# A change to a kernel

A Trainium2 kernel in raw Bass. Each change is traced through the code before it is run; then its result is given, and at the end why.

## The inputs

From the reference program:

~~~python
D_MODEL = 1024
BATCH = 1
SEQ = 1024
DEPTH = 1
CHUNK = 64
CONV_DIM = 512
CONV_WIDTH = 31
SB_HEADS = 8
SB_HEAD_DIM = 64
SB_DIM = SB_HEADS * SB_HEAD_DIM
Q_BLOCK = 128
N_BRANCH = 2
PEER_HEADS = 8
PEER_KEY_DIM = 256
PEER_HALF = PEER_KEY_DIM // 2
N_KEYS = 128
N_EXPERTS = N_KEYS * N_KEYS
PEER_TOPK = 16
TOKEN_BLOCK = 128
LN_EPS = 1e-5
DEEPNORM_ALPHA = (2.0 * DEPTH) ** 0.25
DEEPNORM_BETA = (8.0 * DEPTH) ** -0.25
COL_CONV = 0
COL_Q = COL_CONV + 2 * CONV_DIM
COL_K = COL_Q + SB_DIM
COL_V = COL_K + SB_DIM
COL_GATE = COL_V + SB_DIM
IN_COLS = COL_GATE + N_BRANCH * D_MODEL
kernel_name = "hybrid_conv_stickbreak_peer_deepnorm"
_drawn_inputs = setup_inputs
def setup_inputs(seed: int = 0) -> dict:
    key = jax.random.key(seed)
    ks = jax.random.split(key, 24)
    L, D = DEPTH, D_MODEL
    f32 = jnp.float32
    nrm = lambda k, shape, s: jax.random.normal(k, shape, f32) * s
    x = jax.random.normal(ks[0], (BATCH, SEQ, D), f32)
    w_in = nrm(ks[1], (L, D, IN_COLS), D ** -0.5)
    col_scale = jnp.ones((IN_COLS,), f32).at[COL_V:COL_GATE].set(DEEPNORM_BETA)
    w_in = w_in * col_scale
    b_in = nrm(ks[2], (L, IN_COLS), 0.02)
    conv_w_dw = nrm(ks[3], (L, CONV_WIDTH, CONV_DIM), CONV_WIDTH ** -0.5)
    conv_b_dw = nrm(ks[4], (L, CONV_DIM), 0.02)
    conv_ln_g = 1.0 + nrm(ks[5], (L, CONV_DIM), 0.02)
    conv_ln_b = nrm(ks[6], (L, CONV_DIM), 0.02)
    conv_w_pw2 = nrm(ks[7], (L, CONV_DIM, D), DEEPNORM_BETA * CONV_DIM ** -0.5)
    conv_b_pw2 = nrm(ks[8], (L, D), 0.02)
    sb_w_o = nrm(ks[9], (L, SB_DIM, D), DEEPNORM_BETA * SB_DIM ** -0.5)
    w_out = nrm(ks[10], (L, D, D), DEEPNORM_BETA * D ** -0.5)
    b_out = nrm(ks[11], (L, D), 0.02)
    ln1_g = 1.0 + nrm(ks[12], (L, D), 0.02)
    ln1_b = nrm(ks[13], (L, D), 0.02)
    peer_w_q = nrm(ks[14], (L, D, PEER_HEADS * PEER_KEY_DIM), D ** -0.5)
    peer_keys_1 = nrm(ks[15], (L, PEER_HEADS, N_KEYS, PEER_HALF), PEER_HALF ** -0.5)
    peer_keys_2 = nrm(ks[16], (L, PEER_HEADS, N_KEYS, PEER_HALF), PEER_HALF ** -0.5)
    peer_u = nrm(ks[17], (L, N_EXPERTS, D), D ** -0.5)
    peer_v = nrm(ks[18], (L, N_EXPERTS, D), DEEPNORM_BETA)
    ln2_g = 1.0 + nrm(ks[19], (L, D), 0.02)
    ln2_b = nrm(ks[20], (L, D), 0.02)
    return {"x": x, "w_in": w_in, "b_in": b_in,
            "conv_w_dw": conv_w_dw, "conv_b_dw": conv_b_dw,
            "conv_ln_g": conv_ln_g, "conv_ln_b": conv_ln_b,
            "conv_w_pw2": conv_w_pw2, "conv_b_pw2": conv_b_pw2,
            "sb_w_o": sb_w_o, "w_out": w_out, "b_out": b_out,
            "ln1_g": ln1_g, "ln1_b": ln1_b,
            "peer_w_q": peer_w_q, "peer_keys_1": peer_keys_1, "peer_keys_2": peer_keys_2,
            "peer_u": peer_u, "peer_v": peer_v,
            "ln2_g": ln2_g, "ln2_b": ln2_b}
def setup_inputs(seed=0):
    import zlib
    import numpy as np
    out = dict(_drawn_inputs(seed))
    spreads = {}
    factors = {'b_in': 3.204,
     'conv_b_dw': 3.484,
     'conv_ln_g': 4.199,
     'conv_ln_b': 4.323,
     'conv_b_pw2': 2.834,
     'ln2_g': 2.836,
     'ln2_b': 2.949}
    for name, (base, spread) in spreads.items():
        noise = np.random.default_rng([zlib.crc32(name.encode()), seed]).standard_normal(out[name].shape)
        drawn = base * np.exp(spread * noise) if base else spread * noise
        out[name] = __import__('jax').numpy.asarray(drawn.astype(out[name].dtype))
    for name, factor in factors.items():
        out[name] = (out[name] * factor).astype(out[name].dtype)
    return out
~~~

## The kernel

This version passes the check below. Parts that the changes do not touch are left out, as marked.

~~~python
import math
from contextlib import ExitStack
import concourse.bass as bass
from concourse import mybir
F32 = mybir.dt.float32
F32R = mybir.dt.float32r
BF16 = mybir.dt.bfloat16
U32 = mybir.dt.uint32
ALU = mybir.AluOpType
ACT = mybir.ActivationFunctionType
AX_X = mybir.AxisListType.X
P = 128
D = 1024
S = 1024
KD = D // P
NB = S // P
HALF = 512
CONV = 512
CC = CONV // P
TAPS = 31
PAD = TAPS - 1
HEADS = 8
DH = 64
PAIRS = HEADS // 2
# ... lines 25 to 31 left out
DIAGS = 4
START = 1
KB = 256
C_A, C_G, C_Q, C_K = 0, CC, 2 * CC, 3 * CC
C_GA, C_GB, C_PW = 4 * CC, 4 * CC + KD, 4 * CC + 2 * KD
C_CB = 4 * CC + 3 * KD
C_LG, C_LB = C_CB + CC, C_CB + 2 * CC
C_CW = C_CB + 3 * CC
N_COLS = C_CW + CC * TAPS
class Steps:
    def __init__(self, eng, sem, base=0, started=None):
        self.eng, self.sem, self.base, self.n, self.started = eng, sem, base, 0, started
    def link(self, ins):
        ins.then_inc(self.sem, 1)
        self.n += 1
        if self.started is None:
# ... lines 48 to 50 left out
def wait_alone(eng, sem, value, started):
    value = eng.snap(value)
    eng.wait_ge(started, 1)
    eng.wait_ge(sem, value)
def attention_units():
    return [(Q, kb, hd) for Q in range(S // HALF) for kb in range(4 * Q + 3, -1, -1) for hd in range(2)]
# ... lines 57 to 66 left out
def build(nc, xT_d, x_d, w_proj_d, w_v_d, w_mix_d, w_out_d, w_q_d, keys_d, uv_d, cols_d, bv_d,
          b_out_d, ln1_g_d, ln1_b_d, ln2_g_d, ln2_b_d, out_d):
    ctx = ExitStack()
    with ctx:
        def sem(name):
            return ctx.enter_context(nc.semaphore(name))
        LOW, HIGH = 128, 205
        def overlay(name, first, last, dt):
            with ExitStack() as below:
                if first:
                    below.enter_context(nc.sbuf_tensor(name + "_below", [P, first * KB], F32))
# ... lines 78 to 85 stand in the diff
            n = math.prod(shape)
            arena, first = (arena_low, 0) if kib < LOW else (arena_high, LOW)
            flat = arena[:, int((kib - first) * KB):int((kib - first) * KB) + n]
            if len(shape) == 1:
                return flat
            if len(shape) == 2:
                return flat.rearrange("p (a b) -> p a b", b=shape[1])
            return flat.rearrange("p (a b c) -> p a b c", b=shape[1], c=shape[2])
        xT = at(160, KD, S)
        mixT = at(0, NB, KD, P)
# ... lines 96 to 119 stand in the diff
        acc = at(20, 2, 2, HALF)
        mean_w = at(28, P)
        bv_row = at(28.5, HALF)
        one_row = at(30.5, P)
        tri = at(31, P)
        neg_ones = at(31.5, P)
        w_out = at(64, KD, D)
        b_out_bc = at(96, D)
        mix_blk = at(100, KD, P)
        x_in = at(104, D)
        ln1_g_bc = at(36, D)
        ln1_b_bc = at(40, D)
        keysT = at(197, PH, 2, NKEY)
        x1T = at(32, KD, P)
        ln2_g_bc = at(36, D)
        ln2_b_bc = at(40, D)
        pre2 = at(44, D)
# ... lines 137 to 140 left out
        x1_blk = at(53, D)
        q_nat = at(63, 2 * P)
        gates = at(57, NB, PH * TOPK)
        w_q = at(64, PH, KD, 2 * P)
        ring = at(128, RING, 2 * D)
# ... lines 146 to 148 left out
        def small(name, shape, dt=F32):
            return ctx.enter_context(nc.sbuf_tensor(name, [P] + shape, dt))
        cols = small("cols", [N_COLS])
        q_bias8 = small("q_bias8", [CC])
# ... lines 153 to 173 left out
        ps = ctx.enter_context(nc.psum_tensor("ps", [P, 8, HALF], F32))
        ps_flat = ps[:, :, :].rearrange("p a b -> p (a b)")
        xT_in = [sem(f"xT_in{k}") for k in range(KD)]
        cols_in = sem("cols_in")
        w_in = [sem(f"w_in{j}") for j in range(4)]
        wv_in = sem("wv_in")
        bv_in = sem("bv_in")
        proj_done = sem("proj_done")
        psum_read = [sem(f"psum_read{j}") for j in range(4)]
        v_done = sem("v_done")
# ... lines 184 to 186 left out
        conv_done = sem("conv_done")
        pad_ready = sem("pad_ready")
        consts = sem("consts")
# ... lines 190 to 209 left out
        sp_done = sem("sp_done")
        sp_masked = sem("sp_masked")
        acc_done = sem("acc_done")
        suffix_done = sem("suffix_done")
        att_done = sem("att_done")
        att_masked = sem("att_masked")
        av_done = sem("av_done")
        out_read = sem("out_read")
        wmix_in = [sem(f"wmix_in{j}") for j in range(2)]
# ... lines 219 to 231 stand in the diff
        pre_read = sem("pre_read")
        ln1_step = sem("ln1_step")
        var1_ready = sem("var1_ready")
        std1_ready = sem("std1_ready")
        x1_ready = sem("x1_ready")
        wq_in = sem("wq_in")
        wq0_in = sem("wq0_in")
        wq_rest_in = sem("wq_rest_in")
        keys_in = sem("keys_in")
# ... lines 241 to 270 left out
        def _(sp_eng):
            sp_eng.dma_start(w_ring[:, 0, :, :].rearrange("p a b -> p (a b)"), w_proj_d[0, :, :]).then_inc(w_in[0], 16)
            for k in range(KD):
                sp_eng.dma_start(xT[:, k, :], xT_d[:, k, :]).then_inc(xT_in[k], 16)
            sp_eng.dma_start(cols[:, :], cols_d).then_inc(cols_in, 16)
            for j in range(1, 4):
                sp_eng.dma_start(w_ring[:, j, :, :].rearrange("p a b -> p (a b)"), w_proj_d[j, :, :]).then_inc(w_in[j], 16)
            sp_eng.dma_start(w_v, w_v_d).then_inc(wv_in, 16)
            sp_eng.dma_start(bv_row[0:1, :], bv_d).then_inc(bv_in, 16)
            sp_eng.dma_start(keysT.rearrange("p a b c -> p (a b c)"), keys_d).then_inc(keys_in, 16)
            with sp_eng.Fori(1, 4) as it:
                for j in range(4):
# ... lines 283 to 300 stand in the diff
            sp_eng.dma_start(ln1_b_bc, ln1_b_d.partition_broadcast(P)).then_inc(rows_in, 16)
            sp_eng.dma_start(w_q[:, PH - 1, :, :], w_q_d[:, 0, :, :]).then_inc(wq_in, 16)
            sp_eng.dma_start(w_q[:, PH - 2, :, :], w_q_d[:, PH - 2, :, :]).then_inc(wq_rest_in, 16)
            with sp_eng.Fori(0, PH - 1) as h:
                sp_eng.wait_ge(q_psum, h + 1)
                sp_eng.dma_start(w_q[:, PH - 1, :, :], w_q_d[:, h + 1, :, :]).then_inc(wq_in, 16)
                sp_eng.wait_ge(x1_ready, START + h + 1)
                sp_eng.dma_start(x_in, x_d[bass.ds((h + 1) * P, P), :]).then_inc(x_loaded, 16)
            sp_eng.wait_ge(wout_done, START + NB)
# ... lines 310 to 312 left out
            sp_eng.wait_ge(x1_ready, START + NB)
# ... lines 314 to 317 left out
            with sp_eng.Fori(0, NB) as b:
                sp_eng.wait_ge(out_ready, b + 1)
                sp_eng.dma_start(out_d[bass.ds(b * P, P), :], pre2).then_inc(stored, 16)
            sp_eng.wait_ge(stored, 16 * START + 16 * NB)
        @block.gpsimd
        def _(pool):
            for s in (psum_read + expert_used + mixed +
                      [pre_read, wout_done, conv_done, att_done, sp_done, suffix_done, av_done, acc_done, out_read, z_done, x1_ready, q_ready,
                       qT_ready, score_ready, y_read, idx_ready, idx_copied, x1T_psum]):
                pool.sem_inc(s, START)
            pool.sem_inc(stored, 16 * START)
            pool.memset(conv_in[:, 0:PAD], 0.0).then_inc(pad_ready, 1)
            pool.memset(mean_w, 1.0 / CONV).then_inc(consts, 1)
            pool.memset(one_row[0:1, :], 1.0).then_inc(consts, 1)
            pool.memset(neg_ones, -1.0).then_inc(consts, 1)
            pool.memset(zeros[:, :], 0.0).then_inc(consts, 1)
            pool.memset(tri, -1.0).then_inc(pool_step, 1)
            pool.iota(iota_i[:, :], pattern=[[1, TOPK]], base=0, channel_multiplier=0).then_inc(consts, 1)
# ... lines 336 to 342 stand in the diff
                order = sorted([(u, 0) for u in DIAG_NO] + [(u + 1.5, 1) for u in DIAG_NO])
                for key, what in order:
                    u = int(key) if what == 0 else int(key - 1.5)
                    Q, kb, hd = UNITS[u]
                    c0 = kb * P - Q * HALF
                    if what == 0:
                        wait_alone(pool, sp_done, START + p * NU + u + 1, consts)
                        tile, signal = sp[:, u % 3, c0:c0 + P], sp_masked
                    else:
                        wait_alone(pool, att_done, START + p * NU + u + 1, consts)
# ... lines 353 to 357 left out
            pool.affine_select(out=ident, in_=ident, compare_op=ALU.not_equal, fill=1.0, base=0,
                               pattern=[[-1, P]], channel_multiplier=1).then_inc(consts, 1)
            with pool.Fori(0, NB * PH) as t:
                wait_alone(pool, idx_ready, START + t + 1, consts)
                for s in range(TOPK):
                    if s % RING == 0:
                        pool.tensor_copy(idx_now[:, s:s + RING],
                                         idx_f[:, s:s + RING]).then_inc(idx_copied, 1)
                        wait_alone(pool, idx_copied, START + t * 2 + (s // RING + 1), consts)
                    wait_alone(pool, expert_used[s % RING], START + t * 2 + s // RING, consts)
                    pool.indirect_dma_start(
                        out=ring[:, s % RING, :], out_offset=None, in_=uv_d,
                        in_offset=bass.IndirectOffsetOnAxis(ap=idx_now[:, s:s + 1], axis=0),
                    ).then_inc(gathered[s % RING], 16)
        @block.tensor
        def _(pe):
# ... lines 374 to 388 stand in the diff
            def value_block(b):
                j = b % 4
                if b >= 4:
# ... lines 392 to 399 stand in the diff
            value_block(0)
            value_block(1)
            pe.wait_ge(conv_done, START + CC)
            for h in range(2):
                for c in range(CC):
                    last = nc.tensor.matmul(ps[:, 4 + h, :], mean_w, conv[:, c, h * HALF:(h + 1) * HALF],
                                            start=(c == 0), stop=(c == CC - 1))
            last.then_inc(mean_done, 1)
            value_block(2)
            value_block(3)
            for c in range(CC):
                pe.wait_ge(squared, c + 1)
                for h in range(2):
                    last = nc.tensor.matmul(ps[:, 6 + h, :], mean_w, conv_sq[:, c, h * HALF:(h + 1) * HALF],
                                            start=(c == 0), stop=(c == CC - 1))
            last.then_inc(var_done, 1)
            for b in range(4, NB):
                value_block(b)
            pe.wait_ge(centred, CC)
            pe.wait_ge(std_done, 1)
            for j in range(4):
                pe.wait_ge(psum_read[j], START + 6)
            def score_mm(p, u):
# ... lines 423 to 425 left out
                nc.tensor.matmul(ps[:, z_bank(u), c0:HALF], k_pair[:, kb * P:(kb + 1) * P],
                                 q_pair[:, hd, Q * HALF + c0:(Q + 1) * HALF],
                                 start=True, stop=True, skip_group_check=True).then_inc(z_done, 1)
            def suffix_mm(p, u):
# ... lines 430 to 437 left out
                first = kb == 4 * Q + 3
                last = nc.tensor.matmul(ps[:, z_bank(u), c0:HALF], tri, sp[:, u % 3, c0:HALF],
                                        start=False, stop=True, skip_group_check=True)
                if not first:
                    pe.wait_ge(acc_done, START + p * N_ACC + ACC_NO[u - 2] + 1)
                    last = nc.tensor.matmul(ps[:, z_bank(u), old:HALF], neg_ones, acc[:, hd, (kb + 1) % 2, old:HALF],
                                            start=False, stop=True, skip_group_check=True)
                last.then_inc(suffix_done, 1)
            def value_mm(p, u):
                Q, kb, hd = UNITS[u]
                c0 = max(0, kb * P - Q * HALF)
                first = kb == 4 * Q + 3
# ... lines 450 to 453 left out
                if first and hd == 0:
                    pe.wait_ge(out_read, START + p * 2)
                r = slice(hd * DH, (hd + 1) * DH)
                nc.tensor.matmul(ps[r, 4 + Q, c0:HALF], v_pair[:, kb, hd * DH:(hd + 1) * DH],
                                 att[:, u % 3, c0:HALF],
                                 start=first, stop=(kb == 0), skip_group_check=True).then_inc(av_done, 1)
            with pe.Fori(0, PAIRS) as p:
# ... lines 461 to 471 left out
            pe.wait_ge(swish_done, CC)
            pe.wait_ge(out_read, START + PAIRS * 2)
            with pe.Fori(0, KD // 2) as i:
                for j in range(2):
                    pe.wait_ge(wmix_in[j], (i + 1) * 16)
                    for h in range(2):
                        cs = slice(h * HALF, (h + 1) * HALF)
                        pe.wait_ge(mixed[h], START + i * 2 + j)
                        for g in range(2):
# ... lines 481 to 498 stand in the diff
                if k0 == 0:
                    wait_alone(pe, blk_staged, b + 1, consts)
                    pe.wait_ge(pre_read, START + b)
                for k in range(k0, k1):
                    for h in range(2):
                        last = nc.tensor.matmul(ps[:, 6 + h, :], mix_blk[:, k, :],
                                                w_out[:, k, h * HALF:(h + 1) * HALF],
                                                start=(k == 0), stop=(k == KD - 1))
                if k1 == KD:
                    last.then_inc(wout_done, 1)
            def transposes(b):
                pe.wait_ge(x1_staged, b + 1)
                for k in range(KD):
                    last = nc.tensor.transpose(ps_flat[:, k * P:(k + 1) * P], x1_blk[:, k * P:(k + 1) * P], ident)
                last.then_inc(x1T_psum, 1)
            def queries(r, place):
                pe.wait_ge(q_ready, START + r)
                for k in range(KD):
                    last = nc.tensor.matmul(ps[:, 2, 0:2 * P], x1T[:, k, :], w_q[:, place, k, :],
                                            start=(k == 0), stop=(k == KD - 1))
                last.then_inc(q_psum, 1)
            def query_transposes(r):
                pe.wait_ge(q_ready, START + r + 1)
                pe.wait_ge(qT_ready, START + r)
                for half in range(2):
                    last = nc.tensor.transpose(ps[:, 2, (2 + half) * P:(3 + half) * P],
                                               q_nat[:, half * P:(half + 1) * P], ident)
                last.then_inc(qT_psum, 1)
            def scores(r, h):
                pe.wait_ge(qT_ready, START + r + 1)
                pe.wait_ge(score_ready, START + r)
                for half in range(2):
                    last = nc.tensor.matmul(ps[:, 3, half * P:(half + 1) * P], q_sb[:, half, :],
                                            keysT[:, h, half, :], start=True, stop=True)
                last.then_inc(score_psum, 1)
            def experts(t, g):
                for s in range(2 * g, 2 * g + 2):
                    pe.wait_ge(diag_ready, t * TOPK + s + 1)
                    for h in range(2):
                        last = nc.tensor.matmul(ps[:, 4 + h, :], diag[:, s % DIAGS, :],
                                                ring[:, s % RING, D + h * HALF:D + (h + 1) * HALF],
                                                start=False, stop=False, skip_group_check=True)
                    last.then_inc(expert_used[s % RING], 1)
            def clear_y(b):
                pe.wait_ge(y_read, START + b)
                for h in range(2):
                    nc.tensor.matmul(ps[:, 4 + h, :], zeros[:, 0:P], zeros[:, :], start=True, stop=True,
                                     skip_group_check=True)
            def experts_and_retrieval(t, r, h, place, b5=None):
                for g in range(TOPK // 2):
                    if r is not None and g == 0:
                        queries(r, place)
                    if r is not None and g == 1:
                        query_transposes(r)
                    if r is not None and g == 2:
                        scores(r, h)
                    if b5 is not None and 1 <= g <= 4:
                        wout_mm(b5, 2 * g - 2, 2 * g)
# ... lines 557 to 565 stand in the diff
            pe.wait_ge(wq_in, 16)
            transposes(0)
            pe.wait_ge(x1T_ready, 1)
            queries(0, PH - 1)
            query_transposes(0)
            scores(0, 0)
            clear_y(0)
            with pe.Fori(0, PH - 1) as h:
                wait_alone(pe, wq_in, 16 * h + 32, consts)
# ... lines 575 to 580 left out
            with pe.Fori(1, NB - 1) as b:
                clear_y(b)
                with pe.Fori(0, PH - 1) as h:
                    experts_and_retrieval(b * PH + h, b * PH + h + 1, h + 1, h + 1)
                transposes(b + 1)
                wait_alone(pe, x1T_ready, b + 2, consts)
                experts_and_retrieval(b * PH + (PH - 1), b * PH + PH, 0, 0)
            clear_y(NB - 1)
            with pe.Fori(0, PH - 1) as h:
                experts_and_retrieval(h + (NB - 1) * PH, h + ((NB - 1) * PH + 1), h + 1, h + 1)
            experts_and_retrieval(NB * PH - 1, None, None, None)
        @block.scalar
        def _(act):
# ... lines 594 to 611 stand in the diff
            for c in range(CC):
                act.wait_ge(centred, c + 1)
                nc.scalar.activation(conv_sq[:, c, :], conv[:, c, :], ACT.Square).then_inc(squared, 1)
            for b in range(4):
                value_out(b)
            act.wait_ge(var_done, 1)
            nc.scalar.activation(rstd_row, ps_flat[:, 6 * HALF:8 * HALF], ACT.Sqrt,
                                 bias=eps_col[:, :]).then_inc(std_done, 1)
            for c in range(CC):
# ... lines 621 to 623 left out
            for b in range(4, NB):
                value_out(b)
            def soft_log(p, u):
# ... lines 627 to 630 left out
                nc.scalar.activation(el[:, u % 4, c0:HALF], ps[:, z_bank(u), c0:HALF], ACT.Abs).then_inc(abs_done, 1)
# ... lines 632 to 635 left out
            def weights(p, u):
# ... lines 637 to 640 left out
                nc.scalar.activation(att[:, u % 3, c0:HALF], ps[:, z_bank(u), c0:HALF], ACT.Exp).then_inc(att_done, 1)
            def evacuate(p, Q, last_unit):
                act.wait_ge(av_done, START + p * NU + last_unit + 1)
                nc.scalar.activation(attT[:, p, Q * HALF:(Q + 1) * HALF], ps[:, 4 + Q, :], ACT.Copy).then_inc(out_read, 1)
            act.preload_act_table_set("natural_log_exp_and_others")
            with act.Fori(0, PAIRS) as p:
                soft_log(p, 0)
                soft_log(p, 1)
                for t in range(NU):
                    if t + 2 < NU:
                        soft_log(p, t + 2)
                    weights(p, t)
# ... lines 653 to 664 stand in the diff
                    act.wait_ge(mixed[h], START + m)
                    wait_alone(act, gates_done, m * 2 + h + 1, cols_in)
                    for g in range(2):
                        nc.scalar.activation(gate_tmp[:, h, g, :], ps[:, 4 * h + g, :], ACT.Sigmoid,
# ... lines 669 to 677 stand in the diff
            with act.Fori(0, KD // 2 - 1) as i:
                for j in range(2):
                    sigmoids(i * 2 + j)
                    wait_alone(act, wmix_in[j], i * 16 + 32, cols_in)
                    for g in range(2):
                        round_w(j, g)
            for m in range(KD - 2, KD):
                sigmoids(m)
            def stage_mix(b):
                wait_alone(act, wout_done, START + b, cols_in)
                nc.scalar.activation(mix_blk.rearrange("p a b -> p (a b)"), x1[:, b, :],
                                     ACT.Copy).then_inc(blk_staged, 1)
# ... lines 690 to 692 left out
            def x1_stage(b):
                act.wait_ge(x1T_psum, START + b)
                nc.scalar.activation(x1_blk, x1[:, b, :], ACT.Copy).then_inc(x1_staged, 1)
            def x1T_out(b):
                act.wait_ge(x1T_psum, START + b + 1)
                nc.scalar.activation(x1T.rearrange("p a b -> p (a b)"), ps_flat[:, 0:D], ACT.Copy).then_inc(x1T_ready, 1)
            def q_out(r):
                act.wait_ge(q_psum, r + 1)
                nc.scalar.activation(q_nat, ps[:, 2, 0:2 * P], ACT.Copy).then_inc(q_ready, 1)
            def qT_out(r):
                act.wait_ge(qT_psum, r + 1)
                nc.scalar.activation(q_sb.rearrange("p a b -> p (a b)"), ps[:, 2, 2 * P:4 * P], ACT.Copy).then_inc(qT_ready, 1)
            def score_out(r):
                act.wait_ge(score_psum, r + 1)
                act.wait_ge(idx_ready, START + r)
                nc.scalar.activation(score.rearrange("p a b -> p (a b)"), ps[:, 3, 0:2 * NKEY],
                                     ACT.Copy).then_inc(score_ready, 1)
# ... lines 710 to 712 left out
            def expert_weights(t, g, steps):
# ... lines 714 to 716 left out
                for s in (s0, s0 + 1):
                    last = nc.scalar.activation(wcol[:, s:s + 1], gcol[:, s:s + 1], ACT.Copy,
                                                scale=gates_flat[:, bass.ds(t * TOPK + s, 1)])
                steps.link(last)
                for s in (s0, s0 + 1):
                    f = s - DIAGS
                    act.wait_ge(expert_used[f % RING], START + t * 2 + (f // RING + 1 if f >= 0 else 0))
                    nc.scalar.activation(diag[:, s % DIAGS, :], ident, ACT.Copy,
# ... lines 725 to 728 left out
            def experts_and_retrieval(t, r, b5=None):
                steps = Steps(act, gelu_step, t * TOPK)
                if b5 is not None:
                    stage_mix(b5)
                for g in range(TOPK // 2):
                    if r is not None and g == 7:
                        soft_exp(r)
                    expert_weights(t, g, steps)
                    if r is not None and g == 0:
                        q_out(r)
                    if r is not None and g == 1:
# ... lines 740 to 742 left out
                if b5 is not None:
                    std1(b5)
            act.wait_ge(consts, 7)
# ... lines 746 to 756 left out
            with act.Fori(0, PH - 1) as h:
                act.wait_ge(gates_ready, h + 1)
                experts_and_retrieval(h, h + 1, h + 1)
            act.wait_ge(x1_ready, START + NB)
# ... lines 761 to 765 left out
            with act.Fori(1, NB - 1) as b:
                with act.Fori(0, PH - 1) as h:
# ... lines 768 to 774 left out
            with act.Fori(0, PH - 1) as h:
                act.wait_ge(gates_ready, h + ((NB - 1) * PH + 1))
                experts_and_retrieval(h + (NB - 1) * PH, h + ((NB - 1) * PH + 1))
            act.wait_ge(gates_ready, NB * PH)
            experts_and_retrieval(NB * PH - 1, None)
            finish_std(NB - 1)
        @block.vector
        def _(dve):
# ... lines 783 to 788 stand in the diff
                dve.wait_ge(conv_done, START + c)
                nc.vector.scalar_tensor_tensor(
                    out=conv_in[:, PAD:PAD + S], in0=ps_flat[:, 0:2 * HALF], scalar=cols[:, bass.ds(c + C_A, 1)],
                    in1=glu_gate, op0=ALU.add, op1=ALU.mult).then_inc(psum_read[0], 1)
                dve.wait_ge(psum_read[0], START + c + 1)
                steps = Steps(dve, conv_step, c * PAD)
                steps.link(nc.vector.tensor_scalar(conv[:, c, :], conv_in[:, 0:S],
                                                   cols[:, bass.ds(c * TAPS + C_CW, 1)],
                                                   cols[:, bass.ds(c + C_CB, 1)], ALU.mult, ALU.add))
                for k in range(1, TAPS):
                    ins = nc.vector.scalar_tensor_tensor(
                        out=conv[:, c, :], in0=conv_in[:, k:k + S], scalar=cols[:, bass.ds(c * TAPS + (C_CW + k), 1)],
# ... lines 801 to 803 left out
                ins.then_inc(conv_done, 1)
                assert steps.n == PAD
            dve.wait_ge(conv_done, START + CC)
            dve.wait_ge(mean_done, 1)
            for c in range(CC):
                nc.vector.tensor_tensor(conv[:, c, :], conv[:, c, :], ps_flat[:, 4 * HALF:6 * HALF],
                                        ALU.subtract).then_inc(centred, 1)
            dve.wait_ge(std_done, 1)
            nc.vector.reciprocal(rstd_row, rstd_row).then_inc(rstd_done, 1)
            dve.wait_ge(rstd_done, 1)
            dve.wait_ge(centred, CC)
            for c in range(CC):
                nc.vector.tensor_tensor(conv[:, c, :], conv[:, c, :], rstd_row, ALU.mult).then_inc(normed, 1)
            dve.wait_ge(normed, CC)
            def softplus(p, u):
# ... lines 819 to 823 left out
                nc.vector.scalar_tensor_tensor(out=sp[:, u % 3, c0:HALF], in0=ps[:, z_bank(u), c0:HALF], scalar=0.0,
                                               in1=el[:, u % 4, c0:HALF], op0=ALU.max, op1=ALU.add).then_inc(sp_done, 1)
            def accumulate(p, u):
# ... lines 827 to 832 left out
                first = kb == 4 * Q + 3
# ... lines 834 to 838 left out
                if not first:
# ... lines 840 to 843 left out
            dve.wait_ge(psum_read[3], START + 6)
            dve.wait_ge(q_zeroed, 2)
            with dve.Fori(0, PAIRS) as p:
                dve.wait_ge(z_done, START + p * NU)
                nc.vector.tensor_copy(k_pair, kT[:, p, :])
                for hd in range(2):
                    r = slice(hd * DH, (hd + 1) * DH)
                    last = nc.vector.tensor_copy(q_pair[r, hd, :], qT[r, p, :])
                last.then_inc(k_staged, 1)
                dve.wait_ge(av_done, START + p * NU)
                nc.vector.tensor_copy(v_pair, v_sb[:, :, bass.ds(p * P, P)]).then_inc(v_staged, 1)
                softplus(p, 0)
                for t in range(NU):
# ... lines 857 to 872 stand in the diff
                    dve.wait_ge(sigs_ready, m * 4 + 2 * h + 2)
                    dve.wait_ge(branch_done, m * 2 + h + 1)
                    nc.vector.scalar_tensor_tensor(out=gate_tmp[:, h, 0, :], in0=ps[:, 4 * h + 2, :],
                                                   scalar=cols[:, bass.ds(m + C_PW, 1)], in1=gate_tmp[:, h, 0, :],
                                                   op0=ALU.add, op1=ALU.mult)
                    nc.vector.tensor_tensor(gate_tmp[:, h, 1, :], ps[:, 4 * h + 3, :], gate_tmp[:, h, 1, :],
                                            ALU.mult).then_inc(mix_step, 1)
                    dve.wait_ge(mix_step, m * 2 + h + 1)
                    nc.vector.tensor_tensor(mixT[:, h * CC:(h + 1) * CC, m, :],
                                            gate_tmp[:, h, 0, :].rearrange("p (b t) -> p b t", t=P),
# ... lines 883 to 891 stand in the diff
                for j in range(2):
                    mix(i * 2 + j)
                    for g in range(2):
                        split_w(j, g, i * 2 + (j + 2))
            for m in range(KD - 2, KD):
                mix(m)
            def layer_norm(tile, steps, var_ready, std_ready, turn, g_bc, b_bc, out):
                for h in range(2):
                    last = nc.vector.bn_stats(stats[:, h, :], tile[:, h * HALF:(h + 1) * HALF])
                steps.link(last)
# ... lines 902 to 904 left out
                steps.link(nc.vector.tensor_scalar(tile, tile, mv[:, 0:1], rstd[:, 0:1], ALU.subtract, ALU.mult))
                steps.link(nc.vector.tensor_tensor(tile, tile, g_bc, ALU.mult))
                return nc.vector.tensor_tensor(out, tile, b_bc, ALU.add)
            def x1_block(b):
                steps = Steps(dve, ln1_step, b * 5, consts)
# ... lines 910 to 918 left out
            dve.wait_ge(consts, 6)
# ... lines 920 to 928 left out
            def topk_pairs(steps, r):
# ... lines 930 to 938 left out
                nc.vector.tensor_scalar(soft, top_s[:, :], top_s[:, 0:1], None, ALU.subtract).then_inc(shifted, 1)
            def expert_index(steps, r):
# ... lines 941 to 949 left out
                wait_alone(dve, idx_copied, START + r * 2, consts)
# ... lines 951 to 957 left out
            def dots(b, t, g):
                for s in range(2 * g, 2 * g + 2):
                    dve.wait_ge(gathered[s % RING], (t * 2 + (s // RING + 1)) * 16)
                    last = nc.vector.scalar_tensor_tensor(
                        out=ring[:, s % RING, 0:D], in0=x1[:, b, :], scalar=1.0, in1=ring[:, s % RING, 0:D],
                        op0=ALU.mult, op1=ALU.mult, accum_out=hcol[:, s:s + 1])
                last.then_inc(dots_done, 1)
            def finish(b):
                steps = Steps(dve, ln2_step, b * 4, consts)
# ... lines 967 to 975 left out
            def experts_and_retrieval(b, t, r, b5=None):
                steps = Steps(dve, topk_step, r * TOPK_STEPS, consts)
                for g in range(TOPK // 2):
                    dots(b, t, g)
                    if g == 2:
                        wait_alone(dve, score_ready, START + r + 1, consts)
# ... lines 982 to 990 left out
                if b5 is not None:
# ... lines 992 to 1003 left out
            with dve.Fori(0, PH - 1) as h:
                experts_and_retrieval(0, h, h + 1, h + 1)
            dve.wait_ge(x1_ready, START + NB)
# ... lines 1007 to 1009 left out
            with dve.Fori(1, NB - 1) as b:
                with dve.Fori(0, PH) as h:
                    experts_and_retrieval(b, b * PH + h, b * PH + h + 1)
                finish(b)
            with dve.Fori(0, PH - 1) as h:
                experts_and_retrieval(NB - 1, h + (NB - 1) * PH, h + ((NB - 1) * PH + 1))
            for g in range(TOPK // 2):
                dots(NB - 1, NB * PH - 1, g)
            finish(NB - 1)
def kernel(x, w_in, b_in, conv_w_dw, conv_b_dw, conv_ln_g, conv_ln_b, conv_w_pw2, conv_b_pw2, sb_w_o,
           w_out, b_out, ln1_g, ln1_b, peer_w_q, peer_keys_1, peer_keys_2, peer_u, peer_v, ln2_g, ln2_b):
# ... lines 1021 to 1025 left out
    x2, wi, bi = arr(x), arr(w_in), arr(b_in)
# ... lines 1027 to 1034 left out
    for c in range(CC):
        order += [c * P, CONV + c * P, col_q + c * P, col_k + c * P]
    taps = arr(conv_w_dw).T.reshape(CC, P, TAPS).transpose(1, 0, 2).reshape(P, CC * TAPS)
    data = {
        "xT": ktile(x2.T),
        "x": x2,
        "w_proj": np.stack([slab(wi, c) for c in order]),
        "w_v": ktile(wi[:, col_v:col_g]),
        "w_mix": np.stack([np.concatenate([slab(wi, col_g + m * P), slab(wi, col_g + D + m * P),
                                           slab(arr(conv_w_pw2), m * P), slab(arr(sb_w_o), m * P)], axis=1)
                           for m in range(KD)]),
        "w_out": ktile(arr(w_out)),
# ... lines 1047 to 1060 left out
    out = nc.dram_tensor("out_dram", (S, D), F32, kind="ExternalOutput").ap()
    build(nc, *aps, out)
    r = run_bass_kernel_spmd(nc, [arrays], core_ids=[0])
    return r.results[0]["out_dram"].reshape(1, S, D)
~~~

## The check

Each version is built for the chip and then run in the instruction-level simulator with its race detector on. The run must end, and the outputs must be finite and agree with the reference within bounds. A version can fail by a data race, a semaphore race, a deadlock, NaN or inf, wrong values, a read of memory that it has not written, or a refusal by the build. The simulator fills memory that was never written with NaN and refuses most reads of bytes that still belong to an earlier tile.

## Change 1, to the kernel above

~~~diff
--- before.py
+++ after.py
@@ -78,8 +78,9 @@
                 return below.enter_context(nc.sbuf_tensor(name, [P, (last - first) * KB], dt))
         arena_low = overlay("arena_low", 0, LOW, F32)
         arena_high = overlay("arena_high", LOW, HIGH, F32)
-        x_hi_bytes = overlay("x_hi_bytes", 32, 64, F32R)
-        w_bytes = overlay("w_bytes", 112, 152, F32R)
+        x_hi_bytes = overlay("x_hi_bytes", 64, 96, F32R)
+        w_bytes = overlay("w_bytes", 112, 160, F32R)
+        w1_hi_bytes = overlay("w1_hi_bytes", 4, 20, F32R)
         x_lo_bytes = overlay("x_lo_bytes", 160, 192, F32R)
         ctx.enter_context(nc.sbuf_tensor("arenas", [P, HIGH * KB], F32))
         def at(kib, *shape):
@@ -96,24 +97,33 @@
         x1 = at(0, NB, D)
         qT = at(32, PAIRS, S)
         kT = at(48, PAIRS, S)
-        v_sb = at(64, NB, HALF)
-        gate_tmp = at(152, 2, 2, HALF)
-        w_v = at(80, KD, HALF)
-        attT = at(80, PAIRS, S)
+        v_sb = at(128, NB, HALF)
+        gate_tmp = at(48, 2, 2, HALF)
+        w_v = at(112, KD, HALF)
+        attT = qT
         conv = at(96, CC, S)
-        conv_in = at(112, S + PAD)
-        conv_sq = at(112, CC, S)
+        conv_in = at(20, S + PAD)
+        conv_sq = at(4, CC, S)
         k_pair = at(112, S)
         q_pair = at(120, 2, S)
         v_pair = at(116, NB, P)
-        w_ring = at(129, 4, KD, P)
-        w_mix = at(128, 2, 3 * D)
+        w_ring = at(128, 4, KD, P)
+        w_mix = at(128, 2, 4 * D)[:, :, 0:3 * D]
         x_hi_r = x_hi_bytes[:, :].rearrange("p (a b) -> p a b", b=S)
         x_lo_r = x_lo_bytes[:, :].rearrange("p (a b) -> p a b", b=S)
         w_hi_r = w_bytes[:, 0:4 * D].rearrange("p (a b) -> p a b", b=2 * D)
-        w_lo_r = w_bytes[:, 4 * D:10 * D].rearrange("p (a b) -> p a b", b=3 * D)
+        w_lo_r = w_bytes[:, 4 * D:12 * D].rearrange("p (a b) -> p a b", b=4 * D)
+        w1_hi_r = w1_hi_bytes[:, :].rearrange("p (j a b) -> p j a b", a=KD, b=P)
+        w1_lo_r = w_bytes[:, 4 * D:8 * D].rearrange("p (j a b) -> p j a b", a=KD, b=P)
+        wv_lo_r = w_bytes[:, 0:4 * D].rearrange("p (a b) -> p a b", b=HALF)
+        wv_hi_r = w_bytes[:, 8 * D:12 * D].rearrange("p (a b) -> p a b", b=HALF)
+        def split_products(out, w_pair, x_pair, first, last):
+            (w_hi, w_lo), (x_hi, x_lo) = w_pair, x_pair
+            nc.tensor.matmul(out, w_hi, x_hi, start=first, stop=False)
+            nc.tensor.matmul(out, w_hi, x_lo, start=False, stop=False)
+            return nc.tensor.matmul(out, w_lo, x_hi, start=False, stop=last)
         glu_gate = at(0, S)
-        rstd_row = at(8, S)
+        rstd_row = at(192, S)
         el = at(0, 4, HALF)
         sp = at(8, 3, HALF)
         att = at(14, 3, HALF)
@@ -219,13 +229,17 @@
         gates_done = sem("gates_done")
         x_rounded = sem("x_rounded")
         x_split = sem("x_split")
+        w1_rounded = sem("w1_rounded")
+        w1_split = sem("w1_split")
+        wv_rounded = sem("wv_rounded")
+        wv_split = sem("wv_split")
         w_rounded = sem("w_rounded")
         w_split = sem("w_split")
         branch_done = sem("branch_done")
         sigs_ready = sem("sigs_ready")
         mix_step = sem("mix_step")
         mixed = [sem(f"mixed{j}") for j in range(2)]
-        wout_in = sem("wout_in")
+        wout_in = [sem(f"wout_in{j}") for j in range(2)]
         rows_in = sem("rows_in")
         x_loaded = sem("x_loaded")
         wout_done = sem("wout_done")
@@ -283,18 +297,17 @@
                     sp_eng.wait_ge(proj_done, (it - 1) * 4 + j + 1)
                     sp_eng.dma_start(w_ring[:, j, :, :].rearrange("p a b -> p (a b)"),
                                      w_proj_d[it * 4 + j, :, :]).then_inc(w_in[j], 16)
-            sp_eng.wait_ge(proj_done, 16)
-            sp_eng.wait_ge(conv_done, START + CC)
-            for j in range(2):
-                sp_eng.dma_start(w_mix[:, j, :], w_mix_d[j, :, :]).then_inc(wmix_in[j], 16)
+            sp_eng.wait_ge(v_done, NB)
+            sp_eng.dma_start(w_mix[:, 1, :], w_mix_d[0, :, :]).then_inc(wmix_in[0], 16)
             sp_eng.wait_ge(out_read, START + PAIRS * 2)
-            sp_eng.dma_start(w_out[:, 0:CC, :], w_out_d[:, 0:CC, :]).then_inc(wout_in, 16)
+            sp_eng.dma_start(w_mix[:, 0, :], w_mix_d[1, :, :]).then_inc(wmix_in[1], 16)
             with sp_eng.Fori(1, 4) as it:
                 for j in range(2):
                     sp_eng.wait_ge(branch_done, it * 4 + 2 * j - 2)
-                    sp_eng.dma_start(w_mix[:, j, :], w_mix_d[it * 2 + j, :, :]).then_inc(wmix_in[j], 16)
+                    sp_eng.dma_start(w_mix[:, 1 - j, :], w_mix_d[it * 2 + j, :, :]).then_inc(wmix_in[j], 16)
             sp_eng.wait_ge(branch_done, 2 * KD)
-            sp_eng.dma_start(w_out[:, CC:KD, :], w_out_d[:, CC:KD, :]).then_inc(wout_in, 16)
+            sp_eng.dma_start(w_out[:, 0:CC, :], w_out_d[:, 0:CC, :]).then_inc(wout_in[0], 16)
+            sp_eng.dma_start(w_out[:, CC:KD, :], w_out_d[:, CC:KD, :]).then_inc(wout_in[1], 16)
             sp_eng.dma_start(x_in, x_d[0:P, :]).then_inc(x_loaded, 16)
             sp_eng.dma_start(b_out_bc, b_out_d.partition_broadcast(P)).then_inc(rows_in, 16)
             sp_eng.dma_start(ln1_g_bc, ln1_g_d.partition_broadcast(P)).then_inc(rows_in, 16)
@@ -336,7 +349,21 @@
             pool.wait_ge(pool_step, 1)
             pool.affine_select(out=tri, in_=tri, compare_op=ALU.is_ge, fill=0.0, base=0,
                                pattern=[[-1, P]], channel_multiplier=1).then_inc(consts, 1)
+            for j in range(4):
+                pool.wait_ge(w1_rounded, j + 1)
+                nc.gpsimd.tensor_tensor(w1_lo_r[:, j, :, :], w_ring[:, j, :, :], w1_hi_r[:, j, :, :].bitcast(F32),
+                                        ALU.subtract).then_inc(w1_split, 1)
+            with pool.Fori(1, CC) as it:
+                for j in range(4):
+                    wait_alone(pool, w1_rounded, it * 4 + j + 1, consts)
+                    nc.gpsimd.tensor_tensor(w1_lo_r[:, j, :, :], w_ring[:, j, :, :], w1_hi_r[:, j, :, :].bitcast(F32),
+                                            ALU.subtract).then_inc(w1_split, 1)
+            for k in range(KD):
+                pool.wait_ge(wv_rounded, k + 1)
+                nc.gpsimd.tensor_tensor(wv_lo_r[:, k, :], w_v[:, k, :], wv_hi_r[:, k, :].bitcast(F32),
+                                        ALU.subtract).then_inc(wv_split, 1)
             pool.wait_ge(var_done, 1)
+            pool.wait_ge(psum_read[3], START + 6)
             pool.memset(q_pair[DH:P, 0, :], 0.0).then_inc(q_zeroed, 1)
             pool.memset(q_pair[0:DH, 1, :], 0.0).then_inc(q_zeroed, 1)
             with pool.Fori(0, PAIRS) as p:
@@ -374,15 +401,15 @@
             pe.wait_ge(consts, 6)
             with pe.Fori(0, 4) as it:
                 for j in range(4):
-                    pe.wait_ge(w_in[j], (it + 1) * 16)
+                    pe.wait_ge(w1_split, it * 4 + j + 1)
                     pe.wait_ge(psum_read[j], START + it)
                     for k in range(KD):
                         if j == 0:
-                            pe.wait_ge(xT_in[k], 16)
+                            pe.wait_ge(x_split, k + 1)
                         for h in range(2):
-                            last = nc.tensor.matmul(ps[:, 2 * j + h, :], w_ring[:, j, k, :],
-                                                    xT[:, k, h * HALF:(h + 1) * HALF],
-                                                    start=(k == 0), stop=(k == KD - 1))
+                            cs = slice(h * HALF, (h + 1) * HALF)
+                            last = split_products(ps[:, 2 * j + h, :], (w1_hi_r[:, j, k, :], w1_lo_r[:, j, k, :]),
+                                                  (x_hi_r[:, k, cs], x_lo_r[:, k, cs]), k == 0, k == KD - 1)
                     last.then_inc(proj_done, 1)
             pe.wait_ge(wv_in, 16)
             pe.wait_ge(bv_in, 16)
@@ -392,8 +419,11 @@
                     pe.wait_ge(psum_read[j], START + 5)
                 nc.tensor.matmul(ps[:, j, :], one_row[0:1, :], bv_row[0:1, :], start=True, stop=False)
                 for k in range(KD):
-                    last = nc.tensor.matmul(ps[:, j, :], xT[:, k, b * P:(b + 1) * P],
-                                            w_v[:, k, :], start=False, stop=(k == KD - 1))
+                    if b == 0:
+                        pe.wait_ge(wv_split, k + 1)
+                    ts = slice(b * P, (b + 1) * P)
+                    last = split_products(ps[:, j, :], (x_hi_r[:, k, ts], x_lo_r[:, k, ts]),
+                                          (wv_hi_r[:, k, :], wv_lo_r[:, k, :]), False, k == KD - 1)
                 last.then_inc(v_done, 1)
             for j in range(4):
                 pe.wait_ge(psum_read[j], START + CC)
@@ -481,18 +511,14 @@
                             if h == 0:
                                 pe.wait_ge(w_split, i * 4 + (j * 2 + g + 1))
                             for k in range(KD):
-                                if j == 0 and g == 0:
-                                    pe.wait_ge(x_split, h * KD + k + 1)
                                 ws = slice(g * D + k * P, g * D + (k + 1) * P)
-                                for w, x in ((w_hi_r, x_hi_r), (w_hi_r, x_lo_r), (w_lo_r, x_hi_r)):
-                                    last = nc.tensor.matmul(ps[:, 4 * h + g, :], w[:, j, ws], x[:, k, cs],
-                                                            start=(k == 0 and w is w_hi_r and x is x_hi_r),
-                                                            stop=(k == KD - 1 and w is w_lo_r))
+                                last = split_products(ps[:, 4 * h + g, :], (w_hi_r[:, j, ws], w_lo_r[:, 1 - j, ws]),
+                                                      (x_hi_r[:, k, cs], x_lo_r[:, k, cs]), k == 0, k == KD - 1)
                         last.then_inc(gates_done, 1)
                         for y, src in ((0, conv), (1, attT)):
                             for k in range(CC):
                                 o = 2 * D + y * HALF + k * P
-                                last = nc.tensor.matmul(ps[:, 4 * h + 2 + y, :], w_mix[:, j, o:o + P],
+                                last = nc.tensor.matmul(ps[:, 4 * h + 2 + y, :], w_mix[:, 1 - j, o:o + P],
                                                         src[:, k, cs], start=(k == 0), stop=(k == CC - 1))
                         last.then_inc(branch_done, 1)
             def wout_mm(b, k0, k1):
@@ -557,9 +583,9 @@
                     experts(t, g)
             for h in range(2):
                 pe.wait_ge(mixed[h], START + KD)
-            pe.wait_ge(wout_in, 16)
+            pe.wait_ge(wout_in[0], 16)
             wout_mm(0, 0, CC)
-            pe.wait_ge(wout_in, 32)
+            pe.wait_ge(wout_in[1], 16)
             wout_mm(0, CC, KD)
             pe.wait_ge(consts, 7)
             pe.wait_ge(keys_in, 16)
@@ -594,18 +620,42 @@
             act.wait_ge(cols_in, 16)
             act.wait_ge(eps_ready, 1)
             nc.scalar.mul(q_bias8[:, :], cols[:, C_Q:C_Q + CC], DH ** -0.5).then_inc(qb_ready, 1)
+            def round_w1(j):
+                nc.scalar.activation(w1_hi_r[:, j, :, :], w_ring[:, j, :, :], ACT.Copy).then_inc(w1_rounded, 1)
+            act.wait_ge(w_in[0], 16)
+            round_w1(0)
+            for k in range(KD):
+                act.wait_ge(xT_in[k], 16)
+                nc.scalar.activation(x_hi_r[:, k, :], xT[:, k, :], ACT.Copy).then_inc(x_rounded, 1)
+            for j in range(1, 4):
+                act.wait_ge(w_in[j], 16)
+                round_w1(j)
+            act.wait_ge(wv_in, 16)
+            for k in range(KD):
+                nc.scalar.activation(wv_hi_r[:, k, :], w_v[:, k, :], ACT.Copy).then_inc(wv_rounded, 1)
             act.wait_ge(qb_ready, 1)
-            with act.Fori(0, CC) as c:
+            def projected(c, next_weights):
+                def next_w1(j):
+                    if next_weights:
+                        wait_alone(act, w_in[j], c * 16 + 32, cols_in)
+                        round_w1(j)
                 act.wait_ge(psum_read[0], START + c)
                 wait_alone(act, proj_done, c * 4 + 2, cols_in)
                 nc.scalar.activation(glu_gate, ps_flat[:, 2 * HALF:4 * HALF], ACT.Sigmoid,
                                      bias=cols[:, bass.ds(c + C_G, 1)]).then_inc(psum_read[1], 1)
+                next_w1(0)
                 wait_alone(act, proj_done, c * 4 + 3, cols_in)
                 nc.scalar.activation(qT[:, c, :], ps_flat[:, 4 * HALF:6 * HALF], ACT.Identity,
                                      bias=q_bias8[:, bass.ds(c, 1)], scale=DH ** -0.5).then_inc(psum_read[2], 1)
+                next_w1(1)
                 wait_alone(act, proj_done, c * 4 + 4, cols_in)
                 nc.scalar.activation(kT[:, c, :], ps_flat[:, 6 * HALF:8 * HALF], ACT.Identity,
                                      bias=cols[:, bass.ds(c + C_K, 1)]).then_inc(psum_read[3], 1)
+                next_w1(2)
+                next_w1(3)
+            with act.Fori(0, CC - 1) as c:
+                projected(c, True)
+            projected(CC - 1, False)
             def value_out(b):
                 act.wait_ge(v_done, b + 1)
                 nc.scalar.activation(v_sb[:, b, :], ps[:, b % 4, :], ACT.Copy).then_inc(psum_read[b % 4], 1)
@@ -653,12 +703,8 @@
                     if t == 10:
                         evacuate(p, 0, 7)
                 evacuate(p, 1, NU - 1)
-            def round_x(h):
-                for k in range(KD):
-                    nc.scalar.activation(x_hi_r[:, k, h * HALF:(h + 1) * HALF], xT[:, k, h * HALF:(h + 1) * HALF],
-                                         ACT.Copy).then_inc(x_rounded, 1)
             def round_w(j, g):
-                nc.scalar.activation(w_hi_r[:, j, g * D:(g + 1) * D], w_mix[:, j, g * D:(g + 1) * D],
+                nc.scalar.activation(w_hi_r[:, j, g * D:(g + 1) * D], w_mix[:, 1 - j, g * D:(g + 1) * D],
                                      ACT.Copy).then_inc(w_rounded, 1)
             def sigmoids(m):
                 for h in range(2):
@@ -669,9 +715,7 @@
                                              bias=cols[:, bass.ds(m + (C_GA + g * KD), 1)]).then_inc(sigs_ready, 1)
             act.wait_ge(wmix_in[0], 16)
             round_w(0, 0)
-            round_x(0)
             round_w(0, 1)
-            round_x(1)
             act.wait_ge(wmix_in[1], 16)
             round_w(1, 0)
             round_w(1, 1)
@@ -783,6 +827,10 @@
             nc.vector.memset(eps_col[:, :], EPS).then_inc(eps_ready, 1)
             dve.wait_ge(cols_in, 16)
             dve.wait_ge(pad_ready, 1)
+            for k in range(KD):
+                dve.wait_ge(x_rounded, k + 1)
+                nc.vector.tensor_tensor(x_lo_r[:, k, :], xT[:, k, :], x_hi_r[:, k, :].bitcast(F32),
+                                        ALU.subtract).then_inc(x_split, 1)
             with dve.Fori(0, CC) as c:
                 dve.wait_ge(proj_done, c * 4 + 1)
                 dve.wait_ge(psum_read[1], START + c + 1)
@@ -857,16 +905,10 @@
                     if t + 1 < NU:
                         softplus(p, t + 1)
                     accumulate(p, t)
-            def split_x(h):
-                cs = slice(h * HALF, (h + 1) * HALF)
-                for k in range(KD):
-                    dve.wait_ge(x_rounded, h * KD + k + 1)
-                    nc.vector.tensor_tensor(x_lo_r[:, k, cs], xT[:, k, cs], x_hi_r[:, k, cs].bitcast(F32),
-                                            ALU.subtract).then_inc(x_split, 1)
             def split_w(j, g, turn):
                 gs = slice(g * D, (g + 1) * D)
                 dve.wait_ge(w_rounded, turn * 2 + g + 1)
-                nc.vector.tensor_tensor(w_lo_r[:, j, gs], w_mix[:, j, gs], w_hi_r[:, j, gs].bitcast(F32),
+                nc.vector.tensor_tensor(w_lo_r[:, 1 - j, gs], w_mix[:, 1 - j, gs], w_hi_r[:, j, gs].bitcast(F32),
                                         ALU.subtract).then_inc(w_split, 1)
             def mix(m):
                 for h in range(2):
@@ -883,9 +925,7 @@
                                             gate_tmp[:, h, 1, :].rearrange("p (b t) -> p b t", t=P),
                                             ALU.add).then_inc(mixed[h], 1)
             split_w(0, 0, 0)
-            split_x(0)
             split_w(0, 1, 0)
-            split_x(1)
             split_w(1, 0, 1)
             split_w(1, 1, 1)
             with dve.Fori(0, KD // 2 - 1) as i:
~~~

### Trace

1. Hunks in order.
 - Overlays: `x_hi_bytes` 64-96 KiB, `w_bytes` 112-160, new `w1_hi_bytes` 4-20.
 - Layout: `v_sb` 128-144, `gate_tmp` 48-56, `w_v` 112-128, `attT = qT` 32-48, `conv_in` 20-24.1, `conv_sq` 4-20, `w_ring` 128-144, `w_mix` slots at 128 and 144, `rstd_row` 192-196, `split_products`.
 - Semaphores: `w1_*`, `wv_*`, and `wout_in` becomes a pair.
 - SP: `w_mix` slot 1 after `v_done`, slot 0 after `out_read`; both `w_out` loads after `branch_done`.
 - Pool: subtractions for `w1_lo_r` and `wv_lo_r`, plus a wait before the `q_pair` memsets.
 - PE: split products for projections and values; reversed `w_mix` slots; no `x_split` wait in the gates.
 - Activation: rounding of weights and x; `projected` with its last trip peeled.
 - Vector: the x split moves to the start; `split_w` is in place on slot `1 - j`.

2. Are the views inside their arenas? `w_v` has 4096 words from 112*256 = 28672 and ends at 32768 = 128*256, exactly the end of `arena_low`. `w_bytes` has 12288 words = 48 KiB, and `w_lo_r` takes words 4096 to 12288, that is 128-160. `w_mix` has the same 4096-word slot stride, cut to 3072. So `w_lo_r[:, 1 - j, gs]` covers exactly `w_mix[:, 1 - j, gs]`. `w1_lo_r` matches `w_ring` and `wv_lo_r` matches `w_v` element for element. Each subtraction overwrites its own first input at the same index. `rstd_row` ends at 196, below `keysT` at 197.

3. First projection trip. Activation waits `w_in[0]` 16 and rounds slab 0 (`w1_rounded` 1), then waits `xT_in[k]` and writes `x_hi_r`. Vector waits `x_rounded` k+1 and turns xT into `x_lo_r`. Pool waits `w1_rounded` 1 and signals `w1_split` 1. PE waits `w1_split` 1 and `x_split` k+1. Neither Vector nor Pool waits for the DMA itself; is its landing ordered? Activation waited for it before the rounding instruction that signals them, so it is. No printed PE line reads xT afterwards.

4. Weight reuse. SP reloads slab j in trip `it` after `proj_done` (it-1)*4+j+1. That instruction follows PE's reads of `w1_hi_r` and `w1_lo_r` for j, and the Trainium skill's TensorE page says matmuls complete in program order. `next_w1(j)` waits `w_in[j]` c*16+32: c=0 gives 32, c=2 gives 64, and SP supplies four loads per slab, 64. Hence its write to `w1_hi_r[:, j]` also follows PE's old reads. Pool's old read of that high part precedes the `w1_split` which PE awaited.

5. Counts. `w1_rounded` makes 4 initial plus 3*4 = 16. Pool's loop `Fori(1, CC)` asks for 5..8, 9..12, 13..16. PE asks for up to 3*4+3+1 = 16. The order in both is j = 0,1,2,3, so each count names the right slab. One load per `w_in[j]` is in flight, because `proj_done` for the slab depends on Activation having seen the previous one.

6. Could the new waits close a cycle? At c=0 Activation reads bank pair 1 after `proj_done` 2, then waits `w_in[0]` 32, which needs only `proj_done` 1. The second wait needs `proj_done` 2, already met at 3. The waits for slabs 2 and 3 come after `proj_done` 4. PE's four first slabs need only the initial roundings. At c=1 Activation needs `psum_read[0]` START+1; Vector gives it after `proj_done` 1 and `psum_read[1]` START+1. Pool issues `pad_ready` and its constants before the first `w1_rounded` wait. `projected(3, False)` requests no fifth load. Its plain integers go through `wait_alone` and `bass.ds` as in `wout_mm(0, ...)` and `t = NB * PH - 1`. No cycle.

7. Value weights. Activation writes `wv_hi_r` at 144-160 after `wv_in` 16, clear of `w_ring`. Pool makes eight `wv_split`, and PE waits k+1 in block 0, which precedes all other blocks. `v_sb` now lies on `w_ring`: does `value_out(0)` overwrite live weights? It waits `v_done` 1, on a PE instruction after all 16 projection groups. The bias matmul opens the bank with `start=True`; each product then passes `first=False`, so the bias is kept and added to.

8. `q_pair` at 120-128 overlaps `wv_lo_r`. The old `var_done` wait alone would let the memsets run beside blocks 4 to 7. The new `psum_read[3], START + 6` counts four projection reads, block 3 and block 7; block 7 is the last. Vector's `k_pair` and `v_pair` writes sit behind the same printed wait.

9. Low buffers. `conv_sq` overlaps `w1_hi_r`; its first write waits `centred`, which follows `mean_done`, later on PE than every projection. `glu_gate` 0-4 is clear of `w1_hi_r` at 4. `conv_in` 20-24.1 stops before `mean_w` at 28, and its padding is not touched by 4-20. `el`, `sp` and `att` overlay `conv_sq`: Activation waited `var_done` and Vector waited `std_done`. `acc` overlays `conv_in` only after Vector's own taps. `rstd_row` is read by Vector before `normed`; lines 146-148 could name another buffer at 192-197, and they are left out.

10. `attT = qT`: does `evacuate` destroy a query still needed? It writes row p only. Vector copies qT row p, both heads, into `q_pair` before `k_staged`, and scores read only `q_pair`. The evacuation waits `av_done` for units whose scores used that copy. The PE wait on `k_staged` is in left-out lines. Later rows are untouched, and the branch product reads `attT` after the final `out_read`.

11. Mixing. Slot 1 is loaded after `v_done` 8, when `wv_hi_r` has been read for the last time. Slot 0 is loaded over `v_sb` after the last `out_read`, behind the last `v_pair` copy. `round_w` writes 112-128 after Activation's last `av_done` wait, so the pair buffers are finished. Trip it=1 reloads after `branch_done` 2 and 4; it=3 waits 10 and 12. Each is both halves of the block concerned. Reads use `w_hi_r[:, j]`, `w_lo_r[:, 1 - j]` and `w_mix[:, 1 - j]`, matching the loads. `split_w` with turn 0 and 1 waits `w_rounded` 1..4. The removed x wait is covered by the same engine's projection waits. `gate_tmp` overlays kT, whose last read precedes the last scores.

12. Tail. `w_out` at 64-96 overwrites `x_hi_r` after `branch_done` 16, the last matmul of the mix loop. `ln1_g_bc` and `ln1_b_bc` over `attT` follow the same wait. With two loads in flight, one counter could have mixed their increments; `wout_in[0]` and `wout_in[1]` each wait 16. `x1_blk` at 53 overlaps `gate_tmp`, but is staged from x1, after the mix ends.

13. Operands. Pool's new instructions read and write SBUF only, and the Trainium skill's GPSIMD page lists `tensor_tensor` as an ordinary operation on native partitions, so no cross-core exchange arises. Matmuls keep 128 stationary columns and 512 moving columns within one bank, both sides F32R. Three products drop only low times low, as the gates already do. Since q, k, v and the convolution now carry that error into the top-k choice, a flipped expert is a small risk.

14. Weighing: no fault is found. The riskiest access is Pool's `q_pair` memset over the value weights' low parts, closed by `pool.wait_ge(psum_read[3], START + 6)`. Next is the rewrite of `w1_hi_r`, closed by the `w_in[j]` wait behind `proj_done`. Rounding near top-k ties and the left-out buffers near 192 KiB remain as doubts. The forecast is a pass.

Verdict before the run: it passes the check (chance of passing: 84 in 100).

### Result

The version passed the check.

## Why change 1 passed

A near version failed with a data race:

~~~text
RaceCondition: Single-core race (core 0)
WRITE(arena_high) without proper synchronization with prior op WRITE(arena_high) which is Activation instruction #61, but this WRITE is only synchronized with Activation instructions through #53. The current op is SDMA packets on HWDGE queue of SP (qSPDynamicHW) engines 0,1,2,3,4,5,6,7,8,9,10,11,12,13,14,15 (#28 on engine 0).
Prior Instruction I-2601 : ACT Activation wait:S[v_done]>=7 out=[dt.float32@arena_high_set+3072:[[19712, 128], [1, 512]]] in=[dt.float32@ps_set+1024:[[4096, 128], [1, 512]], 0, 1, 0] func=ActivationFunctionType.Copy  update:S[psum_read2]++1
[cut]
~~~

From that version to this one (the hunks that bear on the fault; 3 others are left out):

~~~diff
--- before.py
+++ after.py
@@ -99,5 +99,5 @@
         kT = at(48, PAIRS, S)
         v_sb = at(128, NB, HALF)
-        gate_tmp = at(152, 2, 2, HALF)
+        gate_tmp = at(48, 2, 2, HALF)
         w_v = at(112, KD, HALF)
         attT = qT
@@ -109,9 +109,9 @@
         v_pair = at(116, NB, P)
         w_ring = at(128, 4, KD, P)
-        w_mix = at(128, 2, 3 * D)
+        w_mix = at(128, 2, 4 * D)[:, :, 0:3 * D]
         x_hi_r = x_hi_bytes[:, :].rearrange("p (a b) -> p a b", b=S)
         x_lo_r = x_lo_bytes[:, :].rearrange("p (a b) -> p a b", b=S)
         w_hi_r = w_bytes[:, 0:4 * D].rearrange("p (a b) -> p a b", b=2 * D)
-        w_lo_r = w_bytes[:, 4 * D:10 * D].rearrange("p (a b) -> p a b", b=3 * D)
+        w_lo_r = w_bytes[:, 4 * D:12 * D].rearrange("p (a b) -> p a b", b=4 * D)
         w1_hi_r = w1_hi_bytes[:, :].rearrange("p (j a b) -> p j a b", a=KD, b=P)
         w1_lo_r = w_bytes[:, 4 * D:8 * D].rearrange("p (j a b) -> p j a b", a=KD, b=P)
~~~

The easiest place to break is the first `w_mix` load, `sp_eng.dma_start(w_mix[:, 1, :], ...)`, issued after only `sp_eng.wait_ge(v_done, NB)`. `v_done` counts PE blocks. It orders PE's reads of `wv_hi_r` (144-160 KiB) before the load, but not Activation's later copies into `v_sb` (128-144 KiB).

The layout keeps this right: `at(128, 2, 4 * D)[:, :, 0:3 * D]` puts slot 1 at 144-156, clear of `v_sb`.

In the near version `at(128, 2, 3 * D)` put slot 1 at 140-152, over `v_sb` blocks 6 and 7. The message names the block 6 copy: `S[v_done]>=7`, output at word 3072, which is 12 KiB into the arena, or 140. It is Activation #61, while the SP load is ordered only through #53.

The wider stride would have put slot 1 over `gate_tmp` at 152-160, so `gate_tmp` moved to 48, and `w_lo_r` took the same 4*D stride. The rule that a PE count does not cover Activation's later writes comes from the code and the message.

Slot 0 does lie over `v_sb`, but its load waits `out_read, START + PAIRS * 2`, after the last `v_pair` copy has been used.

On a chip. No chip run of this version is shown, and a pass in the simulator leaves that open.

The trace in hindsight. Steps 1, 2 and 11 decide it only in part. The slot addresses and `v_sb` at 128-144 are recorded, but step 11 clears slot 1 by "when `wv_hi_r` has been read for the last time" and never tests Activation's `v_sb` copies, of which the same wait leaves those of blocks 4 to 7 unordered. Step 14 ranks the `q_pair` memset as riskiest instead.

Step 6 is false in "Pool issues `pad_ready` and its constants before the first `w1_rounded` wait": six `consts` increments come before it, the seventh (`ident`) after the attention loop; PE there needs six.

Step 10 leans on a left-out `k_staged` wait and step 9 on unseen buffers near 192 KiB. The pass settles both doubts, and the top-k one, for the simulator.

To carry over. When a DMA load is hoisted to wait on a matmul's count, compare its byte range with what another engine still writes after that count, here the copies out of PSUM, as well as with the matmul's own operands.
